# A change to a kernel

A Trainium2 kernel in raw Bass. Each change is traced through the code before it is run; then its result is given, and at the end why.

## The inputs

From the reference program:

~~~python
D_MODEL = 1024
BATCH = 1
SEQ = 1024
DEPTH = 1
GRID_W = 64
HEAD_DIM = 64
RW_HEADS = 4
RW_WIDTH = RW_HEADS * HEAD_DIM
RW_DECAY_RANK = 32
RW_ICLR_RANK = 32
RW_GATE_RANK = 64
RW_GN_EPS = 64e-5
NA_HEADS = 4
NA_WIDTH = NA_HEADS * HEAD_DIM
NA_WIN_ROWS = 8
NA_WIN_COLS = 16
MLA_HEADS = 8
MLA_Q_RANK = 256
MLA_KV_RANK = 128
MLA_NOPE_DIM = 64
MLA_ROPE_DIM = 32
MLA_V_DIM = 64
MLA_WIDTH = MLA_HEADS * MLA_V_DIM
ROPE_THETA = 10000.0
Q_BLOCK = 128
MIX_WIDTH = RW_WIDTH + NA_WIDTH + MLA_WIDTH
RW_IN = 3 * RW_WIDTH + 2 * RW_DECAY_RANK + 2 * RW_ICLR_RANK + RW_GATE_RANK
NA_IN = 3 * NA_WIDTH
MLA_IN = MLA_Q_RANK + MLA_KV_RANK + MLA_ROPE_DIM
IN_WIDTH = RW_IN + NA_IN + MLA_IN
D_FF = -(-8 * D_MODEL // (3 * 256)) * 256
DN_ALPHA = (2 * DEPTH) ** 0.25
DN_BETA = (8 * DEPTH) ** -0.25
LN_EPS = 1e-5
RMS_EPS = 1e-6
NEG_INF = -1e30
kernel_name = "hybrid_rwkv7_natten2d_mla_encoder"
~~~

The reference program's inputs, by name, type and shape:

~~~text
x: float32 [1, 1024, 1024]
ln_in_g: float32 [1024]
ln_in_b: float32 [1024]
w_in: float32 [1, 1024, 2144]
rw_mu: float32 [1, 2, 960]
rw_w0: float32 [1, 2, 256]
rw_w2: float32 [1, 2, 32, 256]
rw_a0: float32 [1, 2, 256]
rw_a2: float32 [1, 2, 32, 256]
rw_g2: float32 [1, 64, 256]
rw_k_k: float32 [1, 256]
rw_k_a: float32 [1, 256]
rw_r_k: float32 [1, 4, 64]
rw_gn_g: float32 [1, 256]
rw_gn_b: float32 [1, 256]
na_rpb: float32 [1, 4, 15, 31]
mla_q_norm_g: float32 [1, 256]
mla_w_q_b: float32 [1, 256, 768]
mla_kv_norm_g: float32 [1, 128]
mla_w_kv_b: float32 [1, 128, 1024]
w_out: float32 [1, 1024, 1024]
ln1_g: float32 [1, 1024]
ln1_b: float32 [1, 1024]
w_ffn_gate: float32 [1, 1024, 2816]
w_ffn_up: float32 [1, 1024, 2816]
w_ffn_down: float32 [1, 2816, 1024]
ln2_g: float32 [1, 1024]
ln2_b: float32 [1, 1024]
~~~

## The kernel

This version passes the check below. Parts that the changes do not touch are left out, as marked.

~~~python
from contextlib import ExitStack
import concourse.bass as bass
from concourse import mybir
F32 = mybir.dt.float32
F32R = mybir.dt.float32r
ALU = mybir.AluOpType
ACT = mybir.ActivationFunctionType
AX = mybir.AxisListType
ds = bass.ds
P = 128
T = 1024
D = 1024
NT = T // P
KT = D // P
HALF = 512
NH = T // HALF
# ... lines 17 to 22 left out
NM = 15
NSHIFT = 8
PW = T + 2
LEVELS = 5
C_ID, C_HEADS, C_ONES, C_REC_F, C_REC_B, C_BEFORE_F, C_BEFORE_B, C_LV = 0, 1, 2, 3, 4, 5, 6, 7
C_LVT = C_LV + LEVELS - 1
C_COLS = C_LVT + LEVELS - 1
# ... lines 30 to 33 left out
    at = 0
# ... lines 35 to 42 left out
IN_BANKS = ((0, 2, 1, 3, 4, 5, 6, 7), (1, 3, 4, 5, 6, 7, 4, 5))
# ... lines 44 to 69 left out
NDR, NDC = 15, 31
# ... lines 71 to 110 left out
        elif kind in TOGETHER:
            banks[job] = (4 + turn[0], 6 + turn[1])
            turn = [1 - turn[0], 1 - turn[1]]
        elif kind in LEVEL_JOBS:
            banks[job] = (4 + 2 * d + turn[d],)
            turn[d] = 1 - turn[d]
        elif kind in ("A", "KR", "R"):
# ... lines 118 to 123 left out
    last, before = {}, {}
    for job in PLAN:
        before[job] = sorted({last[b] for b in banks[job] if b in last})
# ... lines 127 to 132 left out
    def add(self, ins):
        ins.then_inc(self.sem, 1)
        self.n += 1
    def wait(self):
        self.eng.wait_ge(self.sem, self.base + self.n)
    def enter(self, i, each):
        self.start, self.each = self.base + self.n, each
# ... lines 140 to 143 left out
def hybrid_encoder(nc, a, out):
    with ExitStack() as ctx:
# ... lines 146 to 158 left out
        guard_at = 3 * 8192 + (NM * PW + 7) // 8 * 8 + 2048 + 5120
        arena = sb("arena", guard_at + 2 * T + 896)
        X0, MIX0, PR0 = 0, 8192, 16384
        HT0 = (PR0 + NM * PW + 7) // 8 * 8
        VN0 = HT0 + 8192
        WK0 = VN0 + 2048
        def reg(at, cols):
            return arena[:, at:at + cols]
        def rounded(name, at, cols):
            return nc.alloc_sbuf_tensor_at(name, [P, cols], F32R, offset=arena_at + 4 * at)[:, :]
        def cst(c, n=1):
            return consts[:, c * P:(c + n) * P]
        def pcol(name, i=0, rows=slice(0, P)):
            at, n = PARAMS[name]
            assert i < n
            return par[rows, at + i:at + i + 1]
        ident = cst(C_ID)
        resid = reg(X0, 8192).rearrange("p (t c) -> p t c", t=NT)
        mix = reg(MIX0, 8192).rearrange("p (m t) -> p m t", m=8)
        proj = reg(PR0, NM * PW).rearrange("p (m t) -> p m t", m=NM)
        v_na = reg(VN0, 2048).rearrange("p (t c) -> p t c", t=NT)
        NSLOT = 2
# ... lines 181 to 187 left out
        wv_raw = reg(guard_at, 2048).rearrange("p (k c) -> p k c", k=KT)
        wv_parts = [rounded(f"wv_parts{n}", at, 1024) for n, at in
                    enumerate((WK0 + 1024, WK0 + 2048, guard_at, WK0))]
# ... lines 191 to 197 stand in the diff
        na_scale = reg(MIX0 + 6144, 2048).rearrange("p (h t) -> p h t", h=2)
        NU = 32
        Q_UNIT, K_UNIT, V_UNIT, G_UNITS = 2, 9, 12, list(range(14, 29, 2))
        def window(row):
            first = min(max(row - 4, 0), 8)
            return first, first - row + 7
        rope_sb = reg(HT0, T)
        q_hi = [rounded(f"q_hi{b}", HT0 + 2048 + 1024 * b, T) for b in range(2)]
        k_hi = [rounded(f"k_hi{b}", HT0 + 4096 + 1024 * b, T) for b in range(2)]
# ... lines 207 to 213 stand in the diff
        w_q = [reg(guard_at + 2 * T + 128 + 256 * b, 256).rearrange("p (k c) -> p k c", k=2) for b in range(2)]
        w_kv = [reg(guard_at + 2 * T + 640 + P * b, P) for b in range(2)]
        max_row = reg(HT0, 2 * P).rearrange("p (b c) -> p b c", b=2)
        inv_row = [reg(VN0 + 1152, T), reg(guard_at + 128, T)]
        inv_own = [[reg(HT0 + 7168 + 256 * b, 256) for b in range(2)],
                   [reg(guard_at + 2 * T + 128 + 256 * b, 256) for b in range(2)]]
# ... lines 220 to 224 left out
        def halves(ap):
            return ap.rearrange("p (h c) -> p h c", h=NH)
        sh = reg(X0, 8192).rearrange("p (m t) -> p m t", m=NSHIFT)
        r_sh, k_sh, v_sh2, lora_sh, gate_sh = sh[:, 0:2], sh[:, 2:4], sh[:, 4:6], sh[:, 6], sh[:, 7]
        prod = reg(PR0, 16384).rearrange("p (s q t) -> p s q t", s=4, q=4)
        Rt, Kt, Bt, At = (prod[:, j] for j in range(4))
        gate_o, bonus = ([reg(HT0 + at + 2048 * hp, T) for hp in range(2)] for at in (1024, 2048))
# ... lines 232 to 238 stand in the diff
        gate_w = reg(guard_at + 1152, 256).rearrange("p (j c) -> p j c", j=2)
        y_out = mix[:, 0:2]
# ... lines 241 to 250 left out
        at = [0, 0]
# ... lines 252 to 365 left out
        psum = ctx.enter_context(nc.psum_tensor("psum", [P, 8, HALF], F32))
        def bank(b, cols=HALF, rows=slice(0, P)):
            return psum[rows, b, 0:cols]
# ... lines 369 to 384 left out
        dve, pool_own = sem("dve_own"), sem("pool_own")
# ... lines 386 to 392 left out
        wv_in, vproj_done, v_evac, pads, shifted = (sem("wv_in"), sem("vproj_done"), sem("v_evac"), sem("pads"),
                                                    sem("shifted"))
        bias_in, q_diag_ready = sem("bias_in"), sem("q_diag_ready")
# ... lines 396 to 400 left out
        rope_in, sq_ready, ms_done, ms_ready, ms_sd, lat_ready = (sem("rope_in"), sem("sq_ready"), sem("ms_done"),
                                                                  sem("ms_ready"), sem("ms_sd"), sem("lat_ready"))
        kpe_ready, k_ones = sem("kpe_ready"), sem("k_ones")
        pr_q, pr_k, pr_v = sem("pr_q"), sem("pr_k"), sem("pr_v")
# ... lines 405 to 411 left out
        mt_done, mt_copied, max_in = sem("mt_done"), sem("mt_copied"), [sem("max_in0"), sem("max_in1")]
        lora_in, shift_done, lora_act, nrm_sq, nrm_done, nrm_sd, kk_ready, z_done, z_sig = (
            sem("lora_in"), sem("shift_done"), sem("lora_act"), sem("nrm_sq"), sem("nrm_done"), sem("nrm_sd"),
            sem("kk_ready"), sem("z_done"), sem("z_sig"))
# ... lines 416 to 476 left out
        def _(sp):
            for t in range(4):
                sp.dma_start(resid[:, t, :], a["x"][t]).then_inc(rows_in_place[t], 16)
                if t == 0:
                    sp.dma_start(ident, a["consts"][:, 0:P]).then_inc(ident_in, 16)
            for s in range(NSLOT):
                sp.dma_start(w_raw[s], a["w_in"][s]).then_inc(weights_in[s], 16)
            for t in range(4, NT):
                sp.dma_start(resid[:, t, :], a["x"][t]).then_inc(late_rows_in[t // 2 - 2], 16)
            sp.dma_start(consts[:, P:], a["consts"][:, P:]).then_inc(const_in, 16)
            sp.dma_start(wv_raw, a["w_nv"]).then_inc(wv_in, 16)
            with sp.Fori(0, NM // 2 - 1) as i:
                for s in range(NSLOT):
                    sp.wait_ge(p_lo_ready, i * 2 + (s + 1))
                    sp.dma_start(w_raw[s], a["w_in"][i * 2 + (s + 2)]).then_inc(weights_in[s], 16)
# ... lines 492 to 505 stand in the diff
            def head_weights(i, b):
# ... lines 507 to 541 left out
            sp.dma_start(gate_w, a["lora"][:, 8:10, :]).then_inc(lora_in, 16)
# ... lines 543 to 560 left out
            for b in range(2):
                sp.dma_start(ln1_rows[b], a["rows"][2 + b:3 + b, :].partition_broadcast(P)).then_inc(rows1_in, 16)
# ... lines 563 to 566 left out
            def put_out(f):
                sp.wait_ge(ff_ready, count_at(2, f, 1))
                sp.wait_ge(first_sums, f // 2 + 1)
                sp.dma_start(act_dram[:, T * f:T * f + T], part_of(ACT_PLACES[f % KEPT], 0, T)).then_inc(act_out, 16)
# ... lines 571 to 591 left out
            def bring_back(f):
                sp.dma_start(reg(1024 * BACK_PLACES[f], T), act_dram[:, T * f:T * f + T]).then_inc(rows_in_place[f // 4], 16)
# ... lines 594 to 635 left out
            for b in range(2):
                sp.dma_start(ln2_rows[b], a["rows"][4 + b:5 + b, :].partition_broadcast(P)).then_inc(rows2_in, 16)
# ... lines 638 to 645 left out
        def _(pool):
# ... lines 647 to 649 left out
            pool.memset(proj[:, 0:NSHIFT, T + 1:T + 2], 0.0).then_inc(pads, 1)
            pool.wait_ge(late_rows_in[1], 32)
            pool.dma_start(g_row, a["rows"][0:1, :].partition_broadcast(P)).then_inc(rows_in, 16)
            pool.dma_start(b_row, a["rows"][1:2, :].partition_broadcast(P)).then_inc(rows_in, 16)
            pool.wait_ge(rows_in, 32)
            pool.wait_ge(h_lo_ready, 2 * KT)
            for t in range(NT):
# ... lines 657 to 659 left out
                pool.tensor_tensor(resid[:, t, :], resid[:, t, :], b_row, ALU.add).then_inc(resid_ready, 1)
            pool.wait_ge(resid_ready, NT)
            pool.dma_start(resid_dram, reg(X0, 8192)).then_inc(spilled, 16)
            def ones(b):
                pool.memset(k_hi[b][96:97, :].bitcast(F32), 1.0).then_inc(k_ones, 1)
                pool.wait_ge(k_ones, b + 1)
# ... lines 666 to 679 stand in the diff
                row, hp = n // 2, n % 2
                if n >= 2:
                    pool.wait_ge(na_s_done, n - 1)
                for e in range(2):
# ... lines 684 to 693 stand in the diff
                hp = q % 2
                own.add(pool.tensor_tensor(Bt[:, q], Kt[:, q], kk[:, hp], ALU.mult))
                own.wait()
                own.add(pool.tensor_scalar(Kt[:, q], Kt[:, q], pcol("k_a", hp), one_less_ka[:, hp:hp + 1],
# ... lines 698 to 704 left out
                pool.tensor_tensor(Kt[:, q], Kt[:, q], half[q % 2], ALU.mult).then_inc(kb_ready, 1)
# ... lines 706 to 723 left out
            def own_blocks(full, compact, which, i):
                for d in range(2):
                    pool.wait_ge(xt_ready, XTC_AT[d, 4, i])
                    rows64 = halves_of(d)[which]
                    for at in (rows64.start, rows64.start + 32):
                        rows = slice(at, at + 32)
                        pool.tensor_copy(full[d][rows, :, rows], compact[d][rows]).then_inc(xt_full, 1)
# ... lines 731 to 743 left out
            for t in range(NT):
# ... lines 745 to 749 left out
                pool.tensor_tensor(resid[:, t, :], resid[:, t, :], ln1_rows[1], ALU.add).then_inc(resid_ready, 1)
        @block.scalar
        def _(act):
# ... lines 753 to 759 left out
            def p_hi(j):
                act.wait_ge(weights_in[j % 2], 16 * (j // 2) + 16)
                act.activation(w_parts[j % 2][0], w_raw[j % 2], ACT.Copy).then_inc(p_hi_ready, 1)
            def wv_hi(n):
                act.activation(wv_part(n, 0), wv_raw[:, 2 * n:2 * n + 2, :], ACT.Copy).then_inc(wv_hi_ready, 1)
            def turn_in(hf, k):
                if 8 * hf + k >= 4:
                    act.wait_ge(h_lo_ready, 8 * hf + k - 3)
                act.wait_ge(ln_tr, 8 * hf + k + 1)
                act.activation(h_tmp[k % 4], bank(IN_BANKS[hf][k]), ACT.Identity,
                               bias=pcol("ln_in_b", k), scale=pcol("ln_in_g", k)).then_inc(h_tmp_ready[0], 1)
            def hi_in(hf, k):
                turned_in(act, hf, k)
                act.activation(h_hi[k][:, hf * HALF:(hf + 1) * HALF], h_tmp[k % 4], ACT.Copy).then_inc(h_hi_ready, 1)
            sd_in(0)
# ... lines 775 to 787 stand in the diff
                    sd_in(2)
            normalise_in(4)
            sd_in(3)
            normalise_in(6)
            turn_in(1, 0)
# ... lines 793 to 796 left out
            act.sem_inc(evac_a, NSLOT)
            for j in range(NM):
                act.wait_ge(proj_done, j + 1 + NSLOT)
# ... lines 800 to 802 left out
                if j == 9:
                    act.wait_ge(shift_done, 2)
                    act.activation(lora_sh[0:64], lora_sh[0:64], ACT.Tanh).then_inc(lora_act, 1)
                    act.activation(gate_sh[0:64], gate_sh[0:64], ACT.Sigmoid).then_inc(lora_act, 1)
                elif j == 11:
                    act.wait_ge(shift_done, 4)
                    for hp in range(2):
                        act.activation(key_norm[hp], k_sh[:, hp], ACT.Square, scale=pcol("k_k", hp)).then_inc(nrm_sq, 1)
                elif j == NM - 2:
# ... lines 812 to 817 left out
                    for hp in range(2):
                        act.wait_ge(nrm_done, hp + 1)
                        act.activation(halves(key_norm[hp]), psum[:, 4 + 2 * hp:6 + 2 * hp, :], ACT.Sqrt).then_inc(nrm_sd, 1)
            for j, m in enumerate((M_CQ, M_CQ + 1, M_CKV)):
                act.wait_ge(evac_a, m + 1 + NSLOT)
                act.wait_ge(evac_v, m + 1 + NSLOT)
# ... lines 824 to 826 left out
            for t in range(NT):
                act.wait_ge(vproj_done, t + 1)
                act.activation(v_na[:, t, :], bank(V_BANKS[t % 4], 256), ACT.Copy).then_inc(v_evac, 1)
                if t == 1:
# ... lines 831 to 843 stand in the diff
            def copy_keys(i, b, at=5):
                act.wait_ge(pr_k, 2 * i + (b + 1))
                for hf in range(NH):
# ... lines 847 to 858 left out
            def copy_max(i, b, bank0=4):
                act.wait_ge(mt_done, 2 * i + (b + 1))
                act.activation(max_row[0:NT, b, :], psum[0:NT, bank0, 0:P], ACT.Copy).then_inc(mt_copied, 1)
# ... lines 862 to 915 left out
            def head_exps(i, b, ahead, ahead2, with_decays=False, last=False):
                for kt in range(NT):
# ... lines 918 to 923 left out
                    act.activation(halves(e_ring[kt % NE]), psum[:, at:at + 2, :], ACT.Exp, scale=MLA_SCALE).then_inc(e_ready, 1)
# ... lines 925 to 936 left out
                for hf in range(NH):
                    ins = act.activation(mix[64 * b:64 * b + 64, ds(4 + row, 1), HALF * hf:HALF * hf + HALF].rearrange("p o c -> p (o c)"),
                                         psum[64 * hf:64 * hf + 64, 6, :], ACT.Copy)
# ... lines 940 to 945 stand in the diff
            copy_head(0, 1)
# ... lines 947 to 1009 left out
            def turned(hf, n):
                k = (n + 4 * hf) % KT
                act.wait_ge(ln_tr, 2 * KT + 8 * hf + n + 1)
                if hf == 0:
                    act.activation(h_raw[0][:, HALF * k:HALF * k + HALF], bank(n % 4), ACT.Identity,
                                   bias=pcol("ln1_b", k), scale=pcol("ln1_g", k)).then_inc(h_tmp_ready[0], 1)
                else:
                    act.activation(h_raw[1][:, HALF * k:HALF * k + HALF], bank(TURN_BANKS[n % 4]), ACT.Identity,
                                   bias=pcol("ln1_b", k), scale=pcol("ln1_g", k)).then_inc(h_tmp_ready[0], 1)
# ... lines 1019 to 1157 left out
            for t in range(NT):
# ... lines 1159 to 1162 left out
                act.activation(sd[:, t:t + 1], squares[:, t:t + 1], ACT.Sqrt, bias=eps2, scale=1.0 / D).then_inc(sd_ready, 1)
        @block.vector
        def _(v):
# ... lines 1166 to 1187 left out
            def turn_in(hf, k):
                v.wait_ge(h_lo_ready, 8 * hf + k - 3)
                v.wait_ge(ln_tr, 8 * hf + k + 1)
                v.tensor_scalar(h_tmp[k % 4], bank(IN_BANKS[hf][k]), pcol("ln_in_g", k),
                                pcol("ln_in_b", k), ALU.mult, ALU.add).then_inc(h_tmp_ready[1], 1)
# ... lines 1193 to 1196 left out
            def p_lo(j):
                v.wait_ge(p_hi_ready, j + 1)
                v.tensor_tensor(w_parts[j % 2][1], w_raw[j % 2], w_parts[j % 2][0], ALU.subtract).then_inc(p_lo_ready, 1)
# ... lines 1200 to 1207 left out
                stats_in(3, j)
            variance_in(1)
# ... lines 1210 to 1219 stand in the diff
                    variance_in(2)
                elif k == 5:
# ... lines 1222 to 1235 left out
            v.sem_inc(evac_v, NSLOT)
# ... lines 1237 to 1250 left out
            for j in range(NM):
                if j == NM - 1:
                    inverse_norm(0)
                v.wait_ge(proj_done, j + 1 + NSLOT)
                v.tensor_copy(proj[:, j, 1 + HALF:1 + T], bank(2 * (j % 2) + 1)).then_inc(evac_v, 1)
                if j + 2 < NM:
                    p_lo(j + 2)
                if behind <= j < NM - 1:
# ... lines 1259 to 1262 left out
                    v.wait_ge(evac_a, m + 1 + NSLOT)
                    v.wait_ge(evac_v, m + 1 + NSLOT)
# ... lines 1265 to 1277 left out
            for j, n in enumerate((2, 1)):
                v.wait_ge(ms_done, 2 * j + 2)
                v.tensor_scalar(halves(lat_sq[j]), psum[:, 4 + 2 * j:6 + 2 * j, :], 1.0 / (n * P), RMS_EPS,
                                ALU.mult, ALU.add).then_inc(ms_ready, 1)
            def unit_latents(j):
# ... lines 1283 to 1285 left out
                for k in range(2 - j):
                    lat = tok((M_CQ, M_CKV)[j] + k)
                    v.scalar_tensor_tensor(out=lat, in0=lat, scalar=pcol(("qn_g", "kvn_g")[j], k),
# ... lines 1289 to 1312 stand in the diff
                if step == 0:
                    v.wait_ge(pr_q, 2 * i + (b + 1))
                    own.add(v.tensor_tensor(turned, q64, halves(rope_sb[64:96, :]), ALU.mult))
                elif step == 1:
                    own.wait()
                    own.add(v.tensor_tensor(q64, q96, halves(rope_sb[96:128, :]), ALU.mult))
# ... lines 1319 to 1334 left out
            def turned_keys_hi(b):
                v.wait_ge(kpe_ready, 2 * b + 3)
                v.tensor_copy(k_hi[b][64:96, :], k_turned[64:96, :]).then_inc(kpe_ready, 1)
            def turned_keys_lo(b):
                v.wait_ge(kpe_ready, 2 * b + 4)
                v.tensor_tensor(k_lo[b][64:96, :], k_turned[64:96, :], k_hi[b][64:96, :], ALU.subtract).then_inc(kpe_ready, 1)
# ... lines 1341 to 1344 left out
            for n in range(NU):
# ... lines 1346 to 1350 left out
                v.scalar_tensor_tensor(out=na_s[:, b], in0=bank(b), scalar=0.125,
                                       in1=na_bias[hp][:, dr:dr + 8, :].rearrange("p r c -> p (r c)"),
                                       op0=ALU.mult, op1=ALU.add).then_inc(na_s_biased, 1)
# ... lines 1354 to 1363 stand in the diff
                    queries_lo(0, 0, 6)
                elif n == Q_UNIT + 5:
                    turned_queries_lo(0, 0)
# ... lines 1367 to 1370 left out
            v.wait_ge(na_pv, NU)
# ... lines 1372 to 1380 left out
            def centre(q):
# ... lines 1382 to 1385 left out
                v.tensor_tensor(x, x, middle[:, q].unsqueeze(2).to_broadcast([P, NT, P]), ALU.add).then_inc(sums_ready, 1)
# ... lines 1387 to 1402 left out
            def scale_na(hp):
                v.wait_ge(scale_in, 32)
                v.wait_ge(na_mixed, NU)
# ... lines 1406 to 1409 left out
            def recurrence_operands():
# ... lines 1411 to 1415 left out
                for q in range(4):
# ... lines 1417 to 1422 left out
                    else:
                        v.tensor_tensor(At[:, q], Rt[:, q], kk[:, hp], ALU.mult).then_inc(prods_ready, 1)
                    v.wait_ge(prods_ready, PRODS[q] - 1)
                    v.tensor_tensor(Rt[:, q], Rt[:, q], r_sh[:, hp], ALU.mult).then_inc(prods_ready, 1)
# ... lines 1427 to 1929 left out
        def _(pe):
            pe.wait_ge(ident_in, 16)
            def normed(t):
                if t in NORMED_BY_ACT:
# ... lines 1934 to 1943 stand in the diff
                pe.wait_ge(p_lo_ready, b + 1)
                pe.wait_ge(h_lo_ready, 8 * hf + k + 1)
                w_hi_b, w_lo_b = w_parts[b]
                for n, (w, x) in enumerate(((w_hi_b, h_hi), (w_hi_b, h_lo), (w_lo_b, h_hi))):
                    mm = pe.matmul(bank(2 * b + hf), w[:, P * k:P * k + P], x[k][:, hf * HALF:(hf + 1) * HALF],
                                   start=(k == 0 and n == 0), stop=(k == KT - 1 and n == 2), skip_group_check=True)
# ... lines 1950 to 1958 stand in the diff
                first_project(0, 1, k)
# ... lines 1960 to 1976 stand in the diff
            for k in range(3, KT):
# ... lines 1978 to 1993 left out
            def over_channels(b, weights, rhs):
# ... lines 1995 to 2004 stand in the diff
                    pe.wait_ge(evac_a, NM + NSLOT - (t < 2))
                    pe.wait_ge(evac_v, NM + NSLOT - (t < 2))
                else:
                    pe.wait_ge(v_evac, t - 3)
# ... lines 2009 to 2013 left out
                mm.then_inc(vproj_done, 1)
            pe.wait_ge(const_in, 16)
            for hp in range(2):
                pe.wait_ge(nrm_sq, hp + 1)
                over_channels(4 + 2 * hp, cst(C_HEADS), key_norm[hp]).then_inc(nrm_done, 1)
# ... lines 2019 to 2023 left out
            for j, tiles_of in enumerate(((0, 1), (2,))):
                pe.wait_ge(nrm_sd, j + 1)
                for hf in range(NH):
                    for n, m in enumerate(tiles_of):
                        mm = pe.matmul(bank(4 + 2 * j + hf), cst(C_ONES), lat_sq[m][:, hf * HALF:(hf + 1) * HALF],
# ... lines 2029 to 2047 stand in the diff
                                   tok(M_CKV)[:, hf * HALF:(hf + 1) * HALF], start=True, stop=True, skip_group_check=True)
                mm.then_inc(pr_k, 1)
            def head_values(i, b, at=4):
                for t in range(NT):
                    for e in range(2):
                        first = t * P + 64 * e
# ... lines 2054 to 2056 left out
            def guard(i, b, t, bank0=4):
# ... lines 2058 to 2064 left out
                for hf in range(NH):
                    mm = pe.matmul(bank(bank0 + hf), q_hi[b][0:96, t * P:(t + 1) * P],
                                   k_hi[b][0:96, hf * HALF:(hf + 1) * HALF], start=True, stop=True)
                mm.then_inc(g_done, 1)
# ... lines 2069 to 2075 stand in the diff
                    row, hp, b = n // 2, n % 2, n % 2
                    first = window(row)[0]
                    pe.wait_ge(q_diag_ready, 2 * (n + 1))
# ... lines 2079 to 2082 left out
                if 2 <= n <= NU + 1:
                    u = n - 2
                    pe.wait_ge(na_e_ready, u + 1)
                    if u >= 2:
                        pe.wait_ge(na_et_ready, u - 1)
# ... lines 2088 to 2102 stand in the diff
                        for e in range(2):
                            mm = pe.matmul(psum[64 * e:64 * e + 64, 4 + b, 0:64], vals[:, hp * P + 64 * e:hp * P + 64 * e + 64],
# ... lines 2105 to 2113 stand in the diff
                    project_k(0, 0, 6)
                elif n == V_UNIT:
# ... lines 2116 to 2118 left out
                elif n in G_UNITS:
                    pe.wait_ge(kpe_ready, 4)
# ... lines 2121 to 2126 stand in the diff
                    pe.wait_ge(max_ready, 2 * i + (b + 1))
                    pe.wait_ge(q_split, 4 * i + (2 * b + 2))
# ... lines 2129 to 2151 left out
            def values(i, b, first):
                pe.wait_ge(e_ready, 16 * i + (8 * b + first + 2))
                if first == 0:
                    pe.wait_ge(o_ready, 2 * i + (b + 1))
                for kt in (first, first + 1):
                    for c in range(2):
                        for hf in range(NH):
                            rows = slice(64 * hf + 32 * c, 64 * hf + 32 * c + 32)
# ... lines 2160 to 2170 left out
            def head(i, b, ahead, ahead2):
# ... lines 2172 to 2206 left out
                if ahead2:
                    pe.wait_ge(mt_copied, 2 * nxt[0] + (nxt[1] + 1))
                    project_k(i + 1, b)
                    head_values(i + 1, b)
            project_q(0, 1)
            project_k(0, 1)
            head_values(0, 1)
# ... lines 2214 to 2219 stand in the diff
            for b in range(2):
                head(HEADS // 2 - 1, b, b == 0, False)
            for job in PLAN[2:]:
# ... lines 2223 to 2233 left out
                b0 = banks[0]
# ... lines 2235 to 2241 stand in the diff
                    mm = pe.matmul(bank(b0), cst(C_HEADS), bonus[d][:, HALF * m:HALF * m + HALF], start=True, stop=True)
                elif kind == "KR":
                    for hp in range(2):
                        for e in range(2):
                            rows = slice(64 * e, 64 * e + 64)
# ... lines 2247 to 2272 left out
                elif kind in ("G5", "D5"):
# ... lines 2274 to 2278 left out
                    for p in range(2):
                        dst, src = quads(d, p)
                        for h in range(4):
                            out = psum[dst, banks[p], 32 * h:32 * h + 32]
                            if kind == "G5":
                                mm = pe.matmul(out, Araw[i % 2][d][src, h, dst], Xc[d][src, h, :], start=True, stop=True,
                                               skip_group_check=True)
                            else:
                                mm = pe.matmul(out, Xtc[d][dst, h, :], G5[d][dst, h, :], start=True, stop=True,
                                               skip_group_check=True)
                elif kind in TOGETHER:
# ... lines 2290 to 2297 left out
                    for h in range(4):
                        for d in range(2):
                            dst, src = halves_of(d)
                            out = psum[dst, banks[d], 64 * h:64 * h + 64]
                            if kind == "G6":
                                mm = pe.matmul(out, Araw[i % 2][d][src, h, dst], X[d][src, h, src], start=True, stop=True,
                                               skip_group_check=True)
                            else:
                                mm = pe.matmul(out, Xt[d][dst, h, dst], G6[d][dst, h, :], start=True, stop=True,
                                               skip_group_check=True)
# ... lines 2308 to 2315 left out
                elif kind == "AX":
                    taken(pe, ("KR", d, 0, i))
                    taken(pe, ("V", d, 0, i))
                    for h in range(4):
                        for c in range(2):
                            rows = slice(64 * c, 64 * c + 64)
                            pe.matmul(psum[rows, b0, 64 * h:64 * h + 64], KAm[d][:, h, rows],
                                      tokv[d][:, h // 2, 64 * (h % 2):64 * (h % 2) + 64], start=(h == 0), stop=False,
                                      skip_group_check=True)
# ... lines 2325 to 2331 left out
                elif kind == "U":
# ... lines 2333 to 2335 left out
                    for h in range(4):
                        for c in range(2):
                            rows = slice(64 * c, 64 * c + 64)
                            mm = pe.matmul(psum[rows, b0, 64 * h:64 * h + 64], X[d][:, h, rows],
                                           Xs[d][:, h // 2, 64 * (h % 2):64 * (h % 2) + 64], start=True, stop=True,
                                           skip_group_check=True)
# ... lines 2342 to 2487 left out
def tables():
# ... lines 2489 to 2504 left out
    own = 32 * (row // 32) + np.arange(32)[None, :]
# ... lines 2506 to 2509 left out
    c[:, C_BLOCK] = row // 32 == col // 32
# ... lines 2511 to 2518 stand in the diff
    inv = np.power(np.float32(10000.0), -np.arange(0, 32, 2, dtype=np.float32) / np.float32(32)).astype(np.float32)
    ang = (np.arange(T, dtype=np.float32)[:, None] * inv[None, :]).astype(np.float32)
    cos, sin = np.cos(ang).T, np.sin(ang).T
    one = np.concatenate([np.concatenate([cos, cos]), np.concatenate([-sin, sin])], 0)
    return np.ascontiguousarray(np.concatenate([one, one], 0), np.float32)
def layout(x, ln_in_g, ln_in_b, w_in, rw_mu, rw_w0, rw_w2, rw_a0, rw_a2, rw_g2, rw_k_k, rw_k_a,
# ... lines 2525 to 2539 left out
        at, n = PARAMS[name]
# ... lines 2541 to 2555 left out
    lora = np.zeros((10, P, P), f)
    for d in range(2):
        for hp in range(2):
            lora[2 * d + hp, 32 * d:32 * d + 32] = np.asarray(rw_w2)[0, d][:, hp * P:(hp + 1) * P]
            lora[4 + 2 * d + hp, 64 + 32 * d:96 + 32 * d] = np.asarray(rw_a2)[0, d][:, hp * P:(hp + 1) * P]
    for hp in range(2):
# ... lines 2562 to 2586 left out
~~~

## The check

Each version is built for the chip and then run in the instruction-level simulator with its race detector on. The run must end, and the outputs must be finite and agree with the reference within bounds. A version can fail by a data race, a semaphore race, a deadlock, NaN or inf, wrong values, a read of memory that it has not written, or a refusal by the build. The simulator fills memory that was never written with NaN and refuses most reads of bytes that still belong to an earlier tile.

## Change 1, to the kernel above

~~~diff
--- before.py
+++ after.py
@@ -191,7 +191,7 @@
         def wv_part(n, part):
             return wv_parts[n].rearrange("p (k s c) -> p k s c", k=2, s=2)[:, :, part, :]
         v_sh = [reg(HT0 + at, 256 * n).rearrange("p (t c) -> p t c", t=n) for at, n in ((5120, 4), (7168, 3))]
-        na_bias = [reg(HT0 + at, NDR * 64).rearrange("p (r c) -> p r c", r=NDR) for at in (1024, 3072)]
+        na_bias = [reg(WK0 + at, NDR * 64).rearrange("p (r c) -> p r c", r=NDR) for at in (3072, 4096)]
         na_s, na_e, na_et = (reg(MIX0 + at, 2 * HALF).rearrange("p (b c) -> p b c", b=2) for at in (4096, 5120, 6144))
         q_diag = reg(MIX0 + 7168, 2 * P).rearrange("p (b c) -> p b c", b=2)
         na_max, na_sum, na_turned = stats[:, 128:130], stats[:, 184:216], stats[:, 0:32]
@@ -207,7 +207,7 @@
         q_lo = [rounded(f"q_lo{b}", (guard_at + 1152, VN0 + 128)[b], T) for b in range(2)]
         k_lo = [rounded(f"k_lo{b}", (guard_at + 128, HT0 + 1024)[b], T) for b in range(2)]
         q_raw = [reg((guard_at + 1152, VN0 + 128)[b], T) for b in range(2)]
-        k_turned = reg(WK0 + 3200, T)
+        k_turned = reg(HT0 + 1024, T)
         vh = [reg(HT0 + 6144 + HALF * b, HALF).rearrange("p (t c) -> p t c", t=NT) for b in range(2)]
         NE = 4
         e_ring = [reg(WK0 + 128 + 1024 * j, T) for j in (0, 1, 2, 4)]
@@ -232,7 +232,8 @@
         kk = reg(MIX0, 2048).rearrange("p (h t) -> p h t", h=2)
         half = [lora_sh, reg(WK0 + 3200, T)]
         chunk_starts = mix[:, 5]
-        lora_w = reg(guard_at + 1024, 1024).rearrange("p (j c) -> p j c", j=8)
+        lora_w = reg(guard_at + 1024, 768).rearrange("p (j c) -> p j c", j=6)
+        lora_late = reg(WK0 + 2176, 256).rearrange("p (j c) -> p j c", j=2)
         key_norm = [tok(m) for m in (M_LORA, M_GATE)]
         lat_sq = [reg(WK0 + 3072, T), reg(WK0 + 4096, T), tok(M_V)]
         V_BANKS = (2, 3, 0, 1)
@@ -492,14 +493,20 @@
             sp.wait_ge(p_lo_ready, NM - 2)
             sp.dma_start(w_raw[0], a["w_in"][NM - 1]).then_inc(weights_in[0], 16)
             sp.wait_ge(wv_lo_ready, 4)
-            sp.dma_start(lora_w, a["lora"][:, 0:8, :]).then_inc(lora_in, 16)
-            sp.wait_ge(vproj_done, NT)
-            for hp in range(2):
-                sp.dma_start(na_bias[hp], a["rpb"][:, hp]).then_inc(bias_in, 16)
-            sp.dma_start(rope_sb, a["rope"]).then_inc(rope_in, 16)
+            sp.dma_start(lora_w, a["lora"][:, 0:6, :]).then_inc(lora_in, 16)
             for b in range(2):
                 sp.dma_start(w_q[b], a["w_q"][b]).then_inc(weights_in[2 + b], 16)
                 sp.dma_start(w_kv[b], a["w_kv"][b]).then_inc(weights_in[2 + b], 16)
+            sp.wait_ge(lat_ready, 3)
+            for hp in range(2):
+                sp.dma_start(na_bias[hp], a["rpb"][:, hp]).then_inc(bias_in, 16)
+            sp.wait_ge(vproj_done, NT)
+            sp.dma_start(rope_sb, a["rope"]).then_inc(rope_in, 16)
+            sp.dma_start(lora_late, a["lora"][:, 6:8, :]).then_inc(lora_in, 16)
+            sp.wait_ge(v_evac, NT)
+            for n, (first, each) in enumerate(((0, 4), (4, 3))):
+                sp.dma_start(v_sh[n][0:64], v_na[64:128, first:first + each, :]).then_inc(shifted, 16)
+                sp.dma_start(v_sh[n][64:128], v_na[0:64, first + 1:first + 1 + each, :]).then_inc(shifted, 16)
             def head_max(i, b):
                 sp.wait_ge(mt_copied, 2 * i + (b + 1))
                 sp.dma_start(q_raw[b][96:97, :], max_row[0:NT, b, :]).then_inc(max_in[b], 16)
@@ -666,14 +673,6 @@
             pool.wait_ge(vproj_done, NT)
             own.add(pool.memset(q_diag[:, :, :], 0.0))
             own.wait()
-            ones(0)
-            pool.wait_ge(rope_in, 16)
-            pool.wait_ge(lat_ready, 3)
-            pool.tensor_tensor(k_turned[64:96, :], gate_sh[64:96], rope_sb[64:96, :], ALU.mult).then_inc(kpe_ready, 1)
-            pool.tensor_tensor(e_ring[0][64:96, :], gate_sh[96:128], rope_sb[96:128, :], ALU.mult).then_inc(kpe_ready, 1)
-            pool.wait_ge(kpe_ready, 2)
-            pool.tensor_tensor(k_turned[64:96, :], k_turned[64:96, :], e_ring[0][64:96, :], ALU.add).then_inc(kpe_ready, 1)
-            own.wait()
             pool.wait_ge(evac_a, NM + NSLOT)
             pool.wait_ge(evac_v, NM + NSLOT)
             for n in range(NU):
@@ -684,10 +683,23 @@
                     rows = slice(64 * e, 64 * e + 64)
                     pool.tensor_copy(q_diag[rows, n % 2, 64 * e:64 * e + 64],
                                      proj[rows, M_NQ + hp, 1 + 64 * row:1 + 64 * row + 64]).then_inc(q_diag_ready, 1)
+                if n in (2, 3, 5, 7):
+                    pool.wait_ge(q_diag_ready, 2 * (n + 1))
+                if n == 2:
+                    ones(0)
+                elif n == 3:
+                    pool.wait_ge(rope_in, 16)
+                    pool.tensor_tensor(k_turned[64:96, :], gate_sh[64:96], rope_sb[64:96, :], ALU.mult).then_inc(kpe_ready, 1)
+                    pool.wait_ge(kpe_ready, 1)
+                elif n == 5:
+                    pool.tensor_tensor(e_ring[0][64:96, :], gate_sh[96:128], rope_sb[96:128, :], ALU.mult).then_inc(kpe_ready, 1)
+                    pool.wait_ge(kpe_ready, 2)
+                elif n == 7:
+                    pool.tensor_tensor(k_turned[64:96, :], k_turned[64:96, :], e_ring[0][64:96, :], ALU.add).then_inc(kpe_ready, 1)
             pool.wait_ge(q_diag_ready, 2 * NU)
             pool.wait_ge(na_pv, NU)
             ones(1)
-            pool.wait_ge(z_sig, 8)
+            pool.wait_ge(z_sig, 14)
             pool.wait_ge(kk_ready, 2)
             pool.wait_ge(s_done, 1)
             for q in range(4):
@@ -775,13 +787,16 @@
             normalise_in(0)
             sd_in(1)
             normalise_in(1)
-            for j in range(NSLOT):
-                p_hi(j)
+            p_hi(0)
             act.wait_ge(par_in, 16)
             turn_in(0, 0)
+            hi_in(0, 0)
             turn_in(0, 1)
-            for k in range(KT):
+            turn_in(0, 2)
+            for k in range(1, KT):
                 hi_in(0, k)
+                if k == 1:
+                    p_hi(1)
                 if k + 2 < KT:
                     turn_in(0, k + 2)
                 if k == 5:
@@ -831,13 +846,18 @@
                     for j in range(2):
                         act.wait_ge(ms_ready, j + 1)
                         act.activation(lat_sq[j], lat_sq[j], ACT.Sqrt).then_inc(ms_sd, 1)
-            for j in range(8):
-                act.wait_ge(z_done, j + 1)
-                if j == 6:
-                    act.wait_ge(kk_ready, 2)
-                b = 2 * (j % 2) + 4
-                act.activation(halves((Rt if j < 4 else Kt)[:, j % 4]), psum[:, b:b + 2, :], ACT.Sigmoid,
-                               bias=pcol("w0" if j < 4 else "a0", j % 4)).then_inc(z_sig, 1)
+                if 3 <= t < NT - 1:
+                    hp, hf = (t - 3) // 2, (t - 3) % 2
+                    act.wait_ge(z_done, t - 2)
+                    for g in (2, 1, 0):
+                        n = 2 * (g % 2) + hp
+                        act.activation((Rt if g < 2 else Kt)[:, n, HALF * hf:HALF * hf + HALF], bank(4 + g), ACT.Sigmoid,
+                                       bias=pcol("w0" if g < 2 else "a0", n)).then_inc(z_sig, 1)
+            def late_rates(hp):
+                act.wait_ge(z_done, 5 + hp)
+                act.wait_ge(kk_ready, 2)
+                b = (6, 2)[hp]
+                act.activation(halves(Kt[:, 2 + hp]), psum[:, b:b + 2, :], ACT.Sigmoid, bias=pcol("a0", 2 + hp)).then_inc(z_sig, 1)
             def copy_queries(i, b, bank0=0):
                 act.wait_ge(pr_q, 2 * i + (b + 1))
                 act.activation(halves(q_hi[b][0:64, :]), psum[0:64, bank0:bank0 + 2, :], ACT.Copy).then_inc(q_nope, 1)
@@ -940,6 +960,8 @@
                 ins.then_inc(o_ready, 1)
                 if ahead2:
                     copy_head(i + 1, b)
+            for hp in range(2):
+                late_rates(hp)
             act.sem_inc(o_ready, 1)
             copy_queries(0, 1)
             round_max(0, 0)
@@ -1210,10 +1232,11 @@
             scale_in_of(1)
             for t in range(2, 4):
                 normalise_in(t)
-            for j in range(NSLOT):
-                p_lo(j)
+            p_lo(0)
             for k in range(KT):
                 lo_in(0, k)
+                if k == 1:
+                    p_lo(1)
                 if 1 <= k <= 4:
                     stats_in(4 + (k - 1) // 2, (k - 1) % 2)
                 if k == 4:
@@ -1289,24 +1312,16 @@
                                            in1=lat_sq[j], op0=ALU.mult, op1=ALU.mult).then_inc(lat_ready, 1)
             for j in range(2):
                 unit_latents(j)
-            v.wait_ge(vproj_done, NT)
             own.wait()
-            for hp in range(2):
+            def unit_keys(hp):
                 v.scalar_tensor_tensor(out=kk[:, hp], in0=k_sh[:, hp], scalar=pcol("k_k", hp),
                                        in1=key_norm[hp], op0=ALU.mult, op1=ALU.mult).then_inc(kk_ready, 1)
-            v.wait_ge(v_evac, NT)
-            for n, (first, each) in enumerate(((0, 4), (4, 3))):
-                v.tensor_copy(v_sh[n][0:64], v_na[64:128, first:first + each, :]).then_inc(shifted, 1)
-                v.tensor_copy(v_sh[n][64:128], v_na[0:64, first + 1:first + 1 + each, :]).then_inc(shifted, 1)
             v.wait_ge(bias_in, 32)
-            keep = cst(C_COLS)[:, 0:64].unsqueeze(1).to_broadcast([P, NDR, 64])
-            fill = cst(C_COLS)[:, 64:128].unsqueeze(1).to_broadcast([P, NDR, 64])
+            limit = cst(C_COLS)[:, 0:64].unsqueeze(1).to_broadcast([P, NDR, 64])
             for hp in range(2):
-                own.add(v.tensor_tensor(na_bias[hp], na_bias[hp], keep, ALU.mult))
+                own.add(v.tensor_tensor(na_bias[hp], na_bias[hp], limit, ALU.min))
             own.wait()
-            for hp in range(2):
-                own.add(v.tensor_tensor(na_bias[hp], na_bias[hp], fill, ALU.add))
-            own.wait()
+            v.wait_ge(vproj_done, NT)
             def turn_queries(i, b, step, bank0=0):
                 turned = halves(q_raw[b][64:96, :])
                 q64, q96 = psum[64:96, bank0:bank0 + 2, :], psum[96:128, bank0:bank0 + 2, :]
@@ -1354,10 +1369,12 @@
                 v.wait_ge(na_s_biased, n + 1)
                 v.tensor_reduce(na_max[:, b:b + 1], na_s[:, b], AX.X, ALU.max,
                                 negate=True).then_inc(na_max_ready, 1)
-                if n == 0:
+                if n == 9:
                     turned_keys_hi(0)
-                elif n == 1:
+                elif n == 10:
                     turned_keys_lo(0)
+                elif n in (12, 13):
+                    unit_keys(n - 12)
                 elif Q_UNIT < n <= Q_UNIT + 3:
                     turn_queries(0, 0, n - Q_UNIT - 1, 6)
                 elif n == Q_UNIT + 4:
@@ -1934,10 +1951,11 @@
                     pe.wait_ge(norm_act, NORMED_BY_ACT.index(t) + 1)
                 else:
                     pe.wait_ge(norm_ready, NORMED_BY_DVE.index(t) + 1)
-            def turn_in(hf, t, ks):
+            def turn_in(hf, ts, ks):
                 for k in ks:
-                    mm = pe.transpose(psum[:, IN_BANKS[hf][k], P * (t % 4):P * (t % 4) + P],
-                                      resid[:, t, k * P:(k + 1) * P], ident)
+                    for t in ts:
+                        mm = pe.transpose(psum[:, IN_BANKS[hf][k], P * (t % 4):P * (t % 4) + P],
+                                          resid[:, t, k * P:(k + 1) * P], ident)
                     if t % 4 == 3:
                         mm.then_inc(ln_tr, 1)
             def first_project(hf, b, k):
@@ -1950,9 +1968,11 @@
                 if hf and k == KT - 1:
                     mm.then_inc(proj_done, 1)
             pe.sem_inc(proj_done, NSLOT)
-            for t in range(4):
+            normed(0)
+            turn_in(0, (0,), range(KT))
+            for t in range(1, 4):
                 normed(t)
-                turn_in(0, t, range(KT))
+            turn_in(0, range(1, 4), range(KT))
             for k in range(2):
                 first_project(0, 0, k)
             for k in range(2):
@@ -1960,17 +1980,17 @@
             for k in range(2, KT):
                 for b in range(2):
                     first_project(0, b, k)
-            for t in range(4, NT):
-                normed(t)
-                turn_in(1, t, range(6))
+            for ts in ((4, 5), (6, 7)):
+                for t in ts:
+                    normed(t)
+                turn_in(1, ts, range(6))
             for k in range(2):
                 first_project(1, 0, k)
             first_project(1, 1, 0)
             for k in range(2, KT):
                 if k < 4:
                     turned_in(pe, 1, k)
-                    for t in range(4, NT):
-                        turn_in(1, t, (k + 4,))
+                    turn_in(1, range(4, NT), (k + 4,))
                 first_project(1, 0, k)
                 if k in (3, 5):
                     first_project(1, 1, k // 2)
@@ -1995,10 +2015,15 @@
                 for hf in range(NH):
                     mm = pe.matmul(bank(b + hf), weights, rhs[:, hf * HALF:(hf + 1) * HALF], start=True, stop=True)
                 return mm
-            def low_rank(j):
-                if j >= 2:
-                    pe.wait_ge(z_sig, j - 1)
-                over_channels(2 * (j % 2) + 4, lora_w[:, j, :], lora_sh).then_inc(z_done, 1)
+            def low_rank(hp, hf):
+                i = 2 * hp + hf
+                if i:
+                    pe.wait_ge(z_sig, 3 * i)
+                for g in range(3):
+                    rows = slice(32 * g, 32 * g + 32)
+                    mm = pe.matmul(bank(4 + g), lora_w[rows, 2 * g + hp, :], lora_sh[rows, HALF * hf:HALF * hf + HALF],
+                                   start=True, stop=True, skip_group_check=True)
+                mm.then_inc(z_done, 1)
             def token_values(t):
                 b = V_BANKS[t % 4]
                 if t < 4:
@@ -2029,19 +2054,21 @@
                                        start=(n == 0), stop=(n == len(tiles_of) - 1))
                     mm.then_inc(ms_done, 1)
             for t in range(2, NT):
+                if t == 4:
+                    pe.wait_ge(lora_in, 16)
+                    pe.wait_ge(lora_act, 2)
+                    pe.wait_ge(ms_ready, 2)
+                if t >= 4:
+                    low_rank((t - 4) // 2, t % 2)
                 token_values(t)
-            pe.wait_ge(lora_in, 16)
-            pe.wait_ge(lora_act, 2)
-            pe.wait_ge(ms_ready, 2)
-            for j in range(8):
-                low_rank(j)
-            def project_q(i, b, bank0=0):
+            def project_q(i, b, bank0=0, hfs=range(NH)):
                 pe.wait_ge(weights_in[2 + b], 32 * i + 32)
-                for hf in range(NH):
+                for hf in hfs:
                     for k in range(2):
                         mm = pe.matmul(bank(bank0 + hf), w_q[b][:, k, :], tok(M_CQ + k)[:, hf * HALF:(hf + 1) * HALF],
                                        start=(k == 0), stop=(k == 1))
-                mm.then_inc(pr_q, 1)
+                if hfs[-1]:
+                    mm.then_inc(pr_q, 1)
             def project_k(i, b, at=5):
                 for hf in range(NH):
                     mm = pe.matmul(bank(at, rows=slice(64 * hf, 64 * hf + 64)), w_kv[b][:, 0:64],
@@ -2069,7 +2096,9 @@
             def turn_max(i, b, bank0=4):
                 pe.wait_ge(g_max_ready, 16 * i + (8 * b + 8))
                 pe.transpose(psum[0:NT, bank0, 0:P], g_max[:, b, :], ident).then_inc(mt_done, 1)
-            pe.wait_ge(shifted, 4)
+            pe.wait_ge(z_sig, 12)
+            pe.wait_ge(lat_ready, 3)
+            project_q(0, 0, 6, (0,))
             pe.wait_ge(v_evac, NT)
             for n in range(NU + 3):
                 if n < NU:
@@ -2088,15 +2117,19 @@
                     for j in range(4):
                         mm = pe.transpose(psum[:, 2 + u % 2, j * P:(j + 1) * P], na_e[:, u % 2, j * P:(j + 1) * P], ident)
                     mm.then_inc(na_tr, 1)
+                if n == NU + 2:
+                    pe.wait_ge(lora_in, 32)
+                    pe.wait_ge(mt_copied, 1)
+                    over_channels(6, lora_late[:, 0, :], lora_sh).then_inc(z_done, 1)
                 if n >= 3:
                     u = n - 3
                     row, hp, b = u // 2, u % 2, u % 2
                     first = window(row)[0]
                     pe.wait_ge(na_et_ready, u + 1)
+                    if first % 2:
+                        pe.wait_ge(shifted, 64)
                     if u >= 2:
                         pe.wait_ge(na_mixed, u - 1)
-                    else:
-                        pe.wait_ge(z_sig, 8)
                     for j in range(4):
                         at = first // 2 + j
                         vals = v_sh[at // 4][:, at % 4] if first % 2 else v_na[:, at]
@@ -2105,9 +2138,8 @@
                                            na_et[:, b, j * P + 64 * e:j * P + 64 * e + 64],
                                            start=(j == 0), stop=(j == 3), skip_group_check=True)
                     mm.then_inc(na_pv, 1)
-                if n == Q_UNIT:
-                    pe.wait_ge(lat_ready, 3)
-                    project_q(0, 0, 6)
+                if n == 1:
+                    project_q(0, 0, 6, (1,))
                 elif n == K_UNIT:
                     pe.wait_ge(q_nope, 1)
                     pe.wait_ge(q_split, 1)
@@ -2121,6 +2153,7 @@
                     guard(0, 0, G_UNITS.index(n), 6)
                 elif n == G_UNITS[-1] + 2:
                     turn_max(0, 0, 6)
+            over_channels(2, lora_late[:, 1, :], lora_sh).then_inc(z_done, 1)
             pe.wait_ge(na_mixed, NU)
             def scores(i, b, kt, ahead):
                 if kt == 0:
@@ -2214,6 +2247,7 @@
             pe.wait_ge(mt_copied, 1)
             pe.wait_ge(kpe_ready, 7)
             pe.wait_ge(k_ones, 2)
+            pe.wait_ge(z_sig, 14)
             with pe.Fori(0, HEADS // 2 - 1) as i:
                 for b in range(2):
                     head(i, b, True, True)
@@ -2235,7 +2269,7 @@
                 Xc, Xtc = Xcs[i % 2], Xtcs[i % 2]
                 quarter = psum[:, b0, 0:P]
                 if kind == "gate":
-                    pe.wait_ge(lora_in, 32)
+                    pe.wait_ge(lora_in, 48)
                     mm = pe.matmul(bank(b0), gate_w[:, d, :], gate_sh[:, HALF * m:HALF * m + HALF], start=True, stop=True)
                 elif kind == "rk":
                     pe.wait_ge(rk_ready, d + 1)
@@ -2511,8 +2545,7 @@
     j, kc = np.arange(P) % 64, np.arange(64)
     start = np.clip(j - 8, 0, 48)[:, None]
     ok = (kc >= start) & (kc < start + 16)
-    c[:, C_COLS, 0:64] = ok
-    c[:, C_COLS, 64:128] = np.where(ok, 0, -1e30)
+    c[:, C_COLS, 0:64] = np.where(ok, 3e38, -1e30)
     return c.reshape(P, NC * P)
 def rope():
     import numpy as np
~~~

### Trace

**Step 1, hunks in order.**
1. `na_bias` moves to WK0+3072..4032 and WK0+4096..5056.
2. `k_turned` moves to HT0+1024..2048.
3. `lora_w` shrinks to 6 blocks; `lora_late` is new at WK0+2176..2432.
4. SP: lora DMA split, head weights earlier, bias after `lat_ready` 3, `v_sh` filled by four DMAs (`shifted` reaches 64).
5. Pool: `ones(0)` and the `k_turned` work go into units 2, 3, 5, 7; `z_sig` 8 becomes 14.
6. ACT: `p_hi`, `turn_in`, `hi_in` reordered; sigmoids by half at t=3..6; `late_rates` added.
7. DVE: `p_lo(1)` later; `unit_keys` in units 12, 13; mask by `ALU.min`; turned keys in units 9, 10.
8. PE: `turn_in` over several t; `low_rank` with 32 rows into banks 4, 5, 6; `project_q` split; two late `over_channels` (banks 6,7 and 2,3); new waits; gate wait 48.
9. Host: one limit table.

**Step 2, bias region.** Does the bias DMA land on live `lat_sq[0]` or `lat_sq[1]` (WK0+3072, WK0+4096)? Their final readers are the three `unit_latents` operations that increment `lat_ready`, and SP has `wait_ge(lat_ready, 3)`. The next writers are e_ring[2] (2176..3200), e_ring[3] (4224..5248) and half[1] (3200..4224). The exps follow scores, which follow `pe.wait_ge(na_mixed, NU)`. They come after the last biased unit.

**Step 3, `k_turned`.** It coincides exactly with `k_lo[1]`. `turned_keys_lo(1)` computes `k_turned - k_hi[1]` into the same addresses, element for element, after `turned_keys_hi(1)` has read them. Head (0,0)'s hi and lo come at units 9 and 10. When `turned_keys_hi(1)` is called is left out, but its kpe number 5 puts it behind unit 10. rope ends at HT0+1024, so there is no overlap. Pool waits for `vproj_done` NT before writing in HT0.

**Step 4, kpe chain.** The removed `lat_ready` wait also ordered `gate_sh`. Pool now has `rope_in` 16 at n=3, and SP issues rope after `lat_ready` 3 and `vproj_done`, so the order survives transitively. The product at n=3 gives kpe 1, waited; n=5 gives 2, waited; n=7 adds and gives 3. DVE adds only after seeing 3, so no other increment can satisfy Pool's waits. e_ring[0] overlaps `wv_parts[0]` and `[3]`, whose readers ended with `vproj_done`. Each multiply has both inputs on the same start partition.

**Step 5, lora semaphore.** The first DMA gives 16. PE waits 16 at t=4, before token 4. `lora_late` is issued only after `vproj_done` 8, which lies behind that wait, so the 16 is unambiguous. Its target was `wv_parts[1]` (2048..3072), already consumed. The wait for 32 sits in unit 34. gate_w overlaps `q_lo[0]`; the lines before its issue are partly left out, but its use is after the heads. 48 counts all three.

**Step 6, early head weights.** w_q and w_kv occupy guard_at+2176..2944, above `wv_raw`'s end at 2048 and `lora_w`'s at 1792. Whether an input-stage buffer occupies that tail is in left-out lines; no printed one does.

**Step 7, `low_rank`.** The layout puts w2 blocks 2d+hp in rows 32d..32d+32 and a2 d=0 blocks 4+hp in rows 64..96. Code `rows=32g`, block 2g+hp matches g=0,1,2. ACT's n=2(g%2)+hp gives Rt 0/1, Rt 2/3, Kt 0/1. Late blocks 6,7 use all rows with zeros elsewhere. Row tiles write different banks, so the same-bank row-tile hazard of the Trainium skill's PSUM page does not arise. The last matmul's increment covers the earlier ones, since matmuls complete in program order.

**Step 8, its counts.** PE t=4 runs i=0 with no z_sig wait; ACT t=3 waits `z_done` 1, gives 3. PE t=5 waits 3, PE t=7 waits 9, ACT t=6 waits `z_done` 4, total 12. ACT t=4 needs `vproj_done` 5, from token 4, which needs only `v_evac` 1. No cycle. Banks 4..7 were last read for `ms_ready` 2, which PE awaits.

**Step 9, Kt over `key_norm`.** If M_LORA and M_GATE are modules 6 and 7, they lie at columns 6157..8207 of the region; Kt[2], Kt[3] are 6144..8192. Only those collide, and `late_rates` waits `kk_ready` 2. Kt[0] may meet `lat_sq[2]`, consumed before `ms_ready` 2.

**Step 10, late matmuls.** Unit 34 writes banks 6,7: turn_max was unit 30 and `mt_copied` 1 is awaited. Could ACT's copy come after `late_rates`, giving a deadlock? The printed tail runs late_rates, sem_inc, copy_queries, round_max, copy_head with no copy_max, and it precedes `round_max(0, 0)`, which needs its result. The call itself is left out. Banks 2,3 are free, since `na_et_ready` 32 is awaited in unit 34. `project_q(0,1)`, `project_k`, `head_values` use banks 0,1,5,4; `z_sig` 14 precedes the heads. `half[0]` is `lora_sh`; ACT writes it only after its own `z_done` 6.

**Step 11, `shifted`.** Source ranges 64:128 and 0:64 of `v_na` are complete at `v_evac` 8. The first odd window is row 5, unit 10, where PE waits the full 64, all four DMAs. Writers of k_hi[1] over v_sh[0] follow `na_pv` NU.

**Step 12, DVE branch chain.** Units 9, 10, 12, 13 now precede the older `elif`s. Would one hide a left-out branch (1367 to 1370), such as the low key part? Visible branches are 3..7; guards start at 14. Unit 11 is left free, which would suit K_UNIT+2. The lines cannot be seen, so a residual risk stays.

**Step 13, mask.** min(bias, 3e38) keeps bias; min(bias, -1e30) gives -1e30, as before for finite bias. The second own.wait is not needed with one pass. `unit_keys` reads inputs settled by the preceding `own.wait()`.

**Step 14, input stage.** ACT still turns 0..7 and splits 0..7. p_hi(1) precedes turn 3; DVE's p_lo(1) follows lo_in(1), needing only hi_in(1). PE's first need of it comes after projections of k=0,1 on slot 0. `turn_in` increments `ln_tr` once per k, when the final t is 3 or 7; (0,) and (4,5) give none. Totals stay 8 per half.

**Step 15, split queries.** `(0,)[-1]` is 0: no increment; `(1,)` and `range(2)` increment once. Bank 6 follows `z_sig` 12, bank 7 was freed at ms_ready. `pr_q` 1 arrives in unit 1, before DVE's unit 3.

**Step 16, weighing.** No fault was found. The riskiest new access is the late decay-rate pair: `lora_sh` read by PE late while ACT reuses it; ACT's own `z_done` 6 closes it. Remaining doubt is the unseen DVE branches and the tail of the guard area. The forecast is a pass.

Verdict before the run: it passes the check (chance of passing: 82 in 100).

### Result

The version failed with a data race.

~~~text
RaceCondition: Single-core race (core 0)
READ(arena) without proper synchronization with prior op WRITE(arena) that updates rope_in to 16, but this READ only waited on rope_in >= 0. The prior op is SDMA packets on HWDGE queue of SP (qSPDynamicHW) engines 0,1,2,3,4,5,6,7,8,9,10,11,12,13,14,15 (#33 on engine 0).
Prior Instruction I-234 :  SP DMACopy wait:S[vproj_done]>=8 out=[dt.float32@arena_set+31776:[[50080, 128], [1, 1024]]] in=[dt.float32@in_rope_set:[[1024, 128], [1, 1024]]] queue=qSPDynamicHW mode=Copy oob_is_err=True cce_op=AluOpType.bypass single_packet=False ant_dge_precooked=True  update:S[rope_in]+=16
Current Instruction I-4304 : DVE TensorTensor wait:S[pr_q]>=1 out=[dt.float32@arena_set+3253408:[[50080, 32], [1, 1024]]] in=[dt.float32@psum_set+265216:[[4096, 32], [1, 1024]], dt.float32@arena_set+3236896:[[50080, 32], [1, 1024]]] op=AluOpType.mult  update:S[dve_own]++1
~~~

## Trying a fix

The message names SP's rope DMA, the only update of `rope_in`, and a DVE multiply on 32 partitions that waits only for `pr_q` 1. The write starts at 31776; the read's 3236896 is 31776 + 64 * 50080, so it is `rope_sb[64:96]` in step 0 of `turn_queries(0, 0, ...)`, unit 3. DVE never waits for `rope_in` in a printed line. Formerly Pool took `rope_in` 16 before every unit, and its `q_diag_ready` carried that order through PE to DVE. The change moved Pool's wait into `n == 3`, after that unit's `q_diag` copies; only unit 4's copies carry it. `project_q` needs no rope either. A repair needs rope before DVE's first table read. DVE's own wait supplies it directly and leaves Pool's moved work in place; it also covers step 1's `rope_sb[96:128]`.

~~~diff
--- before.py
+++ after.py
@@ -1377,4 +1377,5 @@
                     unit_keys(n - 12)
                 elif Q_UNIT < n <= Q_UNIT + 3:
+                    v.wait_ge(rope_in, 16)
                     turn_queries(0, 0, n - Q_UNIT - 1, 6)
                 elif n == Q_UNIT + 4:
~~~

Each call of `turn_queries` in the units now follows the full 16 of the single rope DMA, and later heads follow in DVE's program order. SP issues rope after `lat_ready` 3 and `vproj_done` 8, neither of which needs a DVE unit, so no cycle arises. No count or space changes. The risk is a second lost ordering behind this one, since Pool's early waits also covered `k_ones` and `kpe_ready`; the printed readers of those wait for themselves, but left-out lines may not. Chance of passing: 80 in 100.

The patched version passed the check.

The run confirms that DVE's own `rope_in` 16 closes the race in the simulator; the patched version was not run on a chip. The patch cures the fault and keeps the moved Pool work. "only unit 4's copies carry it" is too narrow: the copies of every unit from 4 on do. No other printed read of `rope_sb` needs mending.

## Why change 1 failed

The rule that decides: an engine that reads what a DMA wrote must come after that DMA's completion, which the full completion count shows, by its own wait or through a chain. The Trainium skill's DMA page says that data has landed only once the full increment has arrived. A chip could therefore read old bytes at `HT0`; how often was not measured.

At least two chains protected the lines before. Besides the `q_diag_ready` chain that the try names, `turned_keys_hi(0)` ran at n = 0 and waited for `kpe_ready` 3, which lay behind Pool's rope wait. The change moved that call to n = 9.

The trace in hindsight. Steps 4, 12 and 15 missed it. Step 4 established that "Pool now has `rope_in` 16 at n=3" and followed only Pool's reads of `rope_sb`. It did not ask whether the moved block had ordered another engine's reads. Step 12 listed "Units 9, 10, 12, 13" and asked whether an `elif` was hidden, not which waits `turned_keys_hi(0)` had supplied at n = 0. Step 15 reached the place itself, "before DVE's unit 3", but checked only `pr_q` and the banks, not the rope load.

Step 16 is therefore false where it finds no fault, names the late matmul pair as the riskiest new access and confines the doubt to unseen lines, since the fault lies in printed ones. It also calls that pair decay-rate, though `lora_late` holds blocks 6 and 7, which the layout fills from `rw_a2`.

Asking at `elif Q_UNIT < n <= Q_UNIT + 3` for the rope wait on the vector engine would have shown none.

To carry over. When a semaphore wait, or a call containing one, moves later on an engine, list the accesses left ahead of it, on that engine and on those that its signals reach, directly or through other engines. For each access that relied on that wait, find another wait or chain that gives the same order; for a read of a DMA-filled buffer it must prove the DMA complete, as its full count does.
